# A change to a kernel

A Trainium2 kernel in raw Bass. Each change is traced through the code before it is run; then its result is given, and at the end why.

## The inputs

From the reference program:

~~~python
D_MODEL = 1024
BATCH = 1
SEQ = 256
DEPTH = 1
GLA_HEADS = 4
GLA_DK = 128
GLA_DV = 256
GLA_RANK = 16
GLA_TAU = 16.0
GLA_CHUNK = 64
GLA_QK = GLA_HEADS * GLA_DK
GLA_V = GLA_HEADS * GLA_DV
SGU_GROUPS = 8
SGU_CH = D_MODEL // SGU_GROUPS
SGU_W = SGU_GROUPS * SGU_CH
SGU_CHUNK = 128
PEER_HEADS = 8
PEER_NKEYS = 128
PEER_NEXP = PEER_NKEYS * PEER_NKEYS
PEER_DQ = 256
PEER_TOPK = 16
PEER_BLOCK = 128
EPS = 1e-6
IN_SIZES = (GLA_QK, GLA_QK, GLA_V, GLA_V, GLA_RANK, SGU_W, SGU_W, D_MODEL, D_MODEL)
IN_WIDTH = sum(IN_SIZES)
IN_SPLITS = [int(s) for s in np.cumsum(IN_SIZES)[:-1]]
DEPTH_2 = 2
GRID_W = 64
CTX_LEN = 256
ROPE_THETA = 10000.0
Q_BLOCK = 128
MLA_HEADS = 4
MLA_Q_RANK = 256
MLA_KV_RANK = 128
MLA_NOPE = 64
MLA_ROPE = 32
MLA_V = 64
DIFF_HEADS = 4
DIFF_QK = 32
DIFF_V = 2 * DIFF_QK
GQA_HEADS = 8
GQA_KV_HEADS = 2
GQA_DIM = 64
GQA_GROUP = GQA_HEADS // GQA_KV_HEADS
MIX_WIDTH = MLA_HEADS * MLA_V + DIFF_HEADS * DIFF_V + GQA_HEADS * GQA_DIM
def setup_inputs(seed=0):
    out = dict(first_inputs(seed))
    for name, value in second_inputs(seed + 1).items():
        if name != "x":
            out[name + "_2"] = value
    return out
def setup_inputs(seed=0):
    import zlib
    import numpy as np
    out = dict(_drawn_inputs(seed))
    spreads = {}
    factors = {'b_ada': 4.124,
     'norm1_w': 8.0,
     'w_alpha_up': 2.741,
     'b_alpha': 8.0,
     'gla_norm_w': 8.0,
     'sgu_ln_w': 8.0,
     'sgu_ln_b': 8.0,
     'sgu_b': 8.0,
     'norm2_w': 8.0,
     'peer_w_q': 8.0,
     'peer_keys1': 8.0,
     'peer_keys2': 8.0,
     'peer_down': 8.0,
     'peer_up': 8.0,
     'final_norm_w': 2.899,
     'g_attn_pre_2': 2.919,
     'g_mla_q_2': 8.0,
     'g_mla_kv_2': 6.572,
     'lambda_q2_2': 4.18,
     'lambda_k2_2': 7.059,
     'g_diff_sub_2': 24.616,
     'g_gqa_q_2': 8.0,
     'g_gqa_k_2': 8.0,
     'g_ffn_post_2': 2.893,
     'g_attn_post_2': 4.615,
     'lambda_q1_2': 8.0,
     'lambda_k1_2': 8.0}
    for name, (base, spread) in spreads.items():
        noise = np.random.default_rng([zlib.crc32(name.encode()), seed]).standard_normal(out[name].shape)
        drawn = base * np.exp(spread * noise) if base else spread * noise
        out[name] = __import__('jax').numpy.asarray(drawn.astype(out[name].dtype))
    for name, factor in factors.items():
        out[name] = (out[name] * factor).astype(out[name].dtype)
    return out
~~~

## The kernel

This version passes the check below. Parts that the changes do not touch are left out, as marked.

~~~python
import itertools
from contextlib import ExitStack
import numpy as np
import concourse.bass as bass
from concourse import mybir
ALU = mybir.AluOpType
ACT = mybir.ActivationFunctionType
AX = mybir.AxisListType
F32 = mybir.dt.float32
F32R = mybir.dt.float32r
U32 = mybir.dt.uint32
P = 128
EPS = 1e-6
D = 1024
# ... lines 15 to 20 left out
NF = 22
# ... lines 22 to 39 left out
class Points:
# ... lines 41 to 50 left out
    def up(self, name, by, keys):
        sem = self.sem(name)
        self.count[name] += by
        for k in keys:
            self.known[k] = (name, self.count[name])
        return sem, by
    def at(self, *key):
        return self.known.get(key, ("start", 1)) if self.counting else self.known[key]
class Engine:
# ... lines 60 to 62 left out
    def wait_ge(self, *at):
        for p in at:
            if p is not None and self.passed.get(p[0], 0) < p[1]:
                self.passed[p[0]] = p[1]
                self.e.wait_ge(self.points.sem(p[0]), p[1])
    def up(self, *keys):
        name = self.name + "_" + self.stage
        sem, by = self.points.up(name, 1, keys)
        self.own = (name, self.points.count[name])
        return sem, by
# ... lines 73 to 83 left out
def chunk_keys(step):
# ... lines 85 to 96 left out
    if kind == "pd" or (kind == "pe" and a[1] == 0):
        return [("peer", a[0], (0, 1024))]
    if kind == "pu":
        return [("peer", a[0], (1024, 2048))]
    if kind == "pj":
# ... lines 102 to 105 left out
    if kind == "fh":
        return [("ffn", a[0], 2 * a[2] + a[3], (0, 1024))]
# ... lines 108 to 112 left out
def qkv_steps(l, s, full):
    t = (l, s, "a")
    out = [("nT", t, i, k) for i in range(2) for k in range(2)]
    out += [("pj", l, s, 7)] + [("pj", l, s, 0)] * full + [("scl", l, s, "k")] + [("scl", l, s, "q")] * full
    out += [("pj", l, s, j) for j in ((4, 5, 6) if full else (6,))]
    out += [("lr1", l, s, "k"), ("lr2", l, s, "k", 0), ("lr2", l, s, "k", 1), ("kpe", l, s)]
    out += [(n, l, s) for n in ("gn_a", "gn_b", "gn_c", "gn_d")]
    out += [("tr", l, s, "ka", i) for i in range(2)] + [("pj", l, s, 3)]
    if full:
        out += [("lr1", l, s, "q"), ("lr2", l, s, "q", 0), ("lr2", l, s, "q", 1), ("qpe", l, s)]
    out += [("tr", l, s, n, i) for n in (("kk", "pg", "qa") if full else ("kk",)) for i in range(2)]
    out += [("pj", l, s, j) for j in ((1, 2) if full else (2,))]
    return out + [("rd", l, s)] + [("tr", l, s, "pd", i) for i in range(2)]
def qkv_diff_first(l, s):
# ... lines 127 to 137 stand in the diff
UNITS = make_units()
def head_of(n):
    return UNITS[n][1] + {1: 0, 0: 4, 2: 8}[UNITS[n][0]]
def attend_steps(l, s):
    out = []
    for n in range(48):
# ... lines 144 to 150 left out
        out += [("dq", l, s)] * (n == 24) + [("df_a", l, s)] * (n == 25) + [("df_b", l, s)] * (n == 28) + [("dT", l, s)] * (n == 31)
# ... lines 152 to 159 left out
def ffn_steps(l, s):
    out = []
    for j in range(NF + LAG):
        out += [("fh", l, s, j, 0)] * (j < NF) + [("fz", l, s, j - 1)] * (1 <= j <= NF)
        out += [("fh", l, s, j, 1), ("fs", l, s, j)] * (j < NF) + [("fy", l, s, j - LAG)] * (j >= LAG)
    return out + [("fo", l, s), ("an_a", l, s, "f"), ("an_b", l, s, "f")]
COST = {"nT": 0.5, "pj": 5.8, "lr1": 0.6, "lr2": 1.0, "tr": 0.6, "as": 1.0, "at": 0.5, "av": 1.5,
        "op": 5.8, "fh": 2.9, "fy": 2.8, "pd": 2.9, "pu": 2.8, "scl": 0.5, "rd": 1.0,
        "norm_a": 3.0, "norm_b": 4.0, "norm_k": 3.0, "an_a": 3.0, "an_b": 4.0, "peer_out": 3.0, "ada": 1.5}
def weave(a, b):
    cost = lambda steps: [COST.get(s[0], 0.3) for s in steps]
    ca, cb = cost(a), cost(b)
    ta, tb = sum(ca), sum(cb)
    out, i, j, da, db = [], 0, 0, 0.0, 0.0
    while i < len(a) or j < len(b):
        if j == len(b) or (i < len(a) and da / ta <= db / tb):
            out.append(a[i])
            da += ca[i]
            i += 1
        else:
            out.append(b[j])
            db += cb[j]
            j += 1
    return out
def make_plan():
    first, l0, l1 = ("ada",), ("ada2", 0), ("ada2", 1)
    fill = ada_steps(first, range(16, 48)) + [("A2",)]
    late = ada_steps(l0, range(16)) + [("mods", 0, "a")] + ada_steps(l0, range(16, 48))
    last = ada_steps(l1, range(48))
    plan = [("sil",)] + ada_steps(first, range(6)) + [("norm_a", "h1")] + ada_steps(first, range(6, 12))
    plan += [("norm_b", "h1")] + ada_steps(first, range(12, 16)) + [("A1",), ("mix_in",)]
    plan += [("nT", "h1", i, k) for i in range(2) for k in range(2)] + [("alr",)]
    plan += [("qk", j) for j in range(4)] + [("z",)]
# ... lines 193 to 200 left out
    mix += [("sgu", i, j) for i in range(2) for j in range(2)]
    mix += [("r", j) for j in range(1, 4)] + [("ga", j) for j in range(4)] + [("gb", j) for j in range(4)]
    among = {"v": (1, 1, 0, 1), "sv": (1, 0, 2, 2), "r": (2, 2, 2, 2), "ga": (2, 2, 2, 2), "gb": (2, 2, 2, 2)}
    for step in mix:
        plan.append(step)
# ... lines 206 to 212 stand in the diff
        return got
    early = [("pe", j, q) for j in range(NA) for q in range(4)]
    def soon(k, parts=4):
        got, early[:] = early[:k * parts], early[k * parts:]
        return got
    plan += [("top_in",), ("norm_a", "h2"), ("norm_b", "h2")]
    plan += [("nT", "h2", i, k) for i in range(2) for k in range(2)]
    for h in range(8):
        plan += [("wq", h)] + [("t16", h - 1, 0)] * (h > 0) + soon(1, 2) + [("t16", h - 1, 1)] * (h > 0) + soon(1, 2)
        plan += [("sc", h)]
    plan += soon(1) + [("t16", 7, 0)] + soon(1) + [("t16", 7, 1), ("IF",)]
    for i in range(2):
        plan += [("cand", i)] + soon(2)
        for q in range(4):
            plan += [("top2", i, q)] + soon(3 if q < 3 else 2)
        for q, tiles in enumerate((2, 2, 2, 2, 1, 1)):
            plan += [("pick", i, q)] + soon(tiles)
        plan += [("selT", i)]
    rest, n = len(early), 0
    plan += [("oh", 0), ("oh", 1), ("oh", 2)]
    for t in range(128):
        plan += [("g", t)] + [("oh", t + 3)] * (t + 3 < 128)
        while n < rest and (n + 1) * 128 <= (t + 1) * rest:
            plan += soon(1, 1)
            n += 1
    peer = [("pm", SEQ[0])]
    def tile(kind, k, given):
        return [(kind, SEQ[k])] if given else []
    for k in range(P + LAG):
        kept = k < NA
        peer += tile("pl", k + 2, k + 2 < NA) + tile("pd", k, NA <= k < P)
        peer += tile("pm", k + 1, k + 1 < NA) + tile("ph", k - 1, NA < k <= P)
        peer += tile("pu", k - LAG, k >= LAG)
        peer += tile("ph", k, kept) + tile("pm", k, NA <= k < P)
        peer += [("sil2", 0)] * (k == 2) + [("sil3", 0)] * (k == 6)
# ... lines 248 to 275 stand in the diff
ORDER, CHUNKS = [], {}
for _step in PLAN:
    _keys = chunk_keys(_step)
    CHUNKS[_step] = list(range(len(ORDER), len(ORDER) + len(_keys)))
    ORDER += _keys
IS_SPLIT = [k[0] not in ("ada", "ada2") for k in ORDER]
# ... lines 282 to 286 left out
def program(nc, dram, out_d, xs_d, as_d, vec_d, T):
    with ExitStack() as st:
# ... lines 289 to 298 left out
        MOD, AB, ST = sb("MOD", 240), sb("AB", 176), sb("ST", 320)
        TMP, HID = sb("TMP", 2816), sb("HID", 256)
        R = sb("R", 28672)
# ... lines 302 to 309 left out
        ident, iota = con["ident"], con["iota"]
# ... lines 311 to 325 left out
        def ps(*key):
            return bk[T.bank.get(key, 0)][:, :]
# ... lines 328 to 331 left out
        crow, crow2 = TMP[:, 0:1024], TMP[:, 768:2816]
        def modulation(n):
            m, b = ORDER[n][:-2], ORDER[n][-2]
            if m == ("ada",):
                return ("crow",), [(crow, MOD[:, b:b + 1])]
            l, both = m[1], m[1] == 0 or b < 16
# ... lines 338 to 350 stand in the diff
        for l in range(2):
            for s in range(2):
                m = MOD[:, 48 + 96 * l + 48 * s:96 + 96 * l + 48 * s]
                n = 16 * (2 + 4 * l + 2 * s)
                mods[(l, s)] = dict(m=m, A=AB[:, n:n + 8], ga=AB[:, n + 8:n + 16], FA=AB[:, n + 16:n + 24],
                                    gf=AB[:, n + 24:n + 32], B=m[:, 0:8], FB=m[:, 24:32])
# ... lines 357 to 363 left out
        qT, kT, vt = room(1024), room(1024), room(2048)
# ... lines 365 to 372 left out
        S = [room(1024) for _ in range(3)]
        o = room(2048)
        qd, ki, kt, xn = z, eA, la, big
        vt3, sv3, xn3 = v2(vt, 2), v2(sv, 2), v2(xn, 2)
        G16 = Gc.rearrange("p (c t) -> p c t", t=64)
        ktT4 = ktT.rearrange("p (i h k) -> p i h k", i=2, h=4)
        gB1 = lnw
        spot["n"] = 0
        keys = room(256)
# ... lines 382 to 401 left out
        gB2, fn, yb = R[:, L0:L0 + 1024], R[:, L0 + 1024:L0 + 2048], R[:, L0 + 2048:L0 + 3072]
# ... lines 403 to 424 left out
        QS = {}
# ... lines 426 to 456 left out
        def turned(l, s, n, i):
# ... lines 458 to 535 left out
        def sync_program(e):
            sp = Engine(e, "sp", T)
            for n, key in enumerate(ORDER):
# ... lines 539 to 543 left out
                e.dma_start(raw(n), source(key)).then_inc(*T.up(f"raw{n % NRAW}", 16, [("raw", n)]))
            out3 = out_d.rearrange("b (i p) d -> p (b i) d", p=P)
            for i in range(2):
                sp.wait_ge(T.at("x3" if i else "x3a", 1, 0, "f"))
                e.dma_start(out3[:, i, :], LX[0][:, i, :]).then_inc(*T.up(f"d_out{i}", 16, [("stored", i)]))
            sp.wait_ge(T.at("stored", 0), T.at("stored", 1), T.at("saved"))
        @block.gpsimd
        def gpsimd_program(e):
            pool = Engine(e, "pool", T)
            def load(name, out, in_):
                e.dma_start(out, in_).then_inc(*T.up("d_" + name, 16, [(name,)]))
            def power(out, a, n, *key):
                pool.wait_ge(T.at("rs_a", *key))
                e.tensor_tensor(out, a, con["half"][:, 0:n], ALU.pow).then_inc(*pool.up(("rs_p",) + key))
            def mask(ap, pattern, start, cm, *keys):
                e.affine_select(out=ap, in_=ap, compare_op=ALU.is_ge, fill=0.0, base=start, pattern=pattern,
                                channel_multiplier=cm).then_inc(*pool.up(*keys))
            def sil():
                load("x", X3, dram["x"].rearrange("b (i p) d -> p (b i) d", p=P))
                load("walr", walr, dram["walr"][:, :])
                load("wau", wau[0:16, :], dram["wau"][:, :])
                pool.wait_ge(T.at("cons"))
            def sil2(l):
                if l == 0:
# ... lines 568 to 574 stand in the diff
                power(r, ss, 2, "norm", t)
            def mix_in():
                pool.wait_ge(T.at("A1"))
                for name, d, at in (("gws", gws, 0), ("lnw", lnw, 1024), ("lnb", lnb, 2048)):
                    load(name, d, dram["rows"][at:at + 1024].partition_broadcast(P))
                load("sgw", sgw, dram["sgw"][:, :])
                e.memset(msk, 1.0).then_inc(*pool.up())
                pool.wait_ge(pool.own)
                e.memset(msk.rearrange("p (a b) -> p a b", b=64)[:, :, 0:1], 0.0).then_inc(*pool.up(("msk",)))
# ... lines 584 to 593 left out
                    power(stat(12, 2), stat(10, 2), 2, "ln")
            def on():
                power(stat(24, 8), stat(16, 8), 8, "on")
            def top_in():
                pool.wait_ge(T.at("x1", 3), T.at("full", ("wout", 3)))
                load("keys", keys, dram["keys"][:, :])
# ... lines 600 to 613 stand in the diff
            def gB(l, s, k):
                pool.wait_ge(T.at("full", ("av", l, s, 5)) if k == "a" else T.at("scaled", ("op", l, s, 3)))
                row_of((l, s, k), QS[(l, s)]["gB"])
                if k == "a":
                    for n in ("A", "B"):
# ... lines 619 to 624 stand in the diff
                load("fn", fn, dram["rows"][3072:4096].partition_broadcast(P))
            def nT(t, i, k):
                if (i, k) == (1, 1) and t[2:] == ("a",):
                    l, s = t[:2]
                    q = QS[(l, s)]
                    pool.wait_ge(T.at("hT", t, 1), T.at("full", ("nT", t, 1, 1)))
# ... lines 631 to 633 left out
            def scl(l, s, n):
                off = 56 if n == "k" else 62
                power(stat(off + 2, 2, s), stat(off, 2, s), 2, "scl", l, s, n)
            def gn_a(l, s):
# ... lines 638 to 643 left out
            steps = {"vt": turn_rows, "gB": gB, "sil": sil, "sil2": sil2, "norm_a": norm, "norm_k": norm, "mix_in": mix_in, "AT": at_, "ln": ln, "on": on,
                     "top_in": top_in, "c_in": c_in, "nT": nT, "scl": scl, "gn_a": gn_a,
# ... lines 646 to 651 left out
        def scalar_program(e):
            act = Engine(e, "act", T)
            def A(out, in_, func, *points, bias=0.0, scale=1.0, accum=None):
                if accum is None:
                    ins = e.activation(out, in_, func, bias=bias, scale=scale)
                else:
                    ins = e.activation(out, in_, func, bias=bias, scale=scale, accum_out=accum)
                ins.then_inc(*act.up(*points))
# ... lines 660 to 675 left out
                A(Hs[0][:, 4 * k:4 * k + 4, i * P:(i + 1) * P], v2(ps(*key), 4), ACT.Copy, ("turned",) + key)
            def sil_():
                e.dma_start(crow, dram["rows"][4736:5760].partition_broadcast(P)).then_inc(*T.up("d_crow", 16, [("crow_in",)]))
                e.dma_start(cols[:, :], dram["cols"][:, :]).then_inc(*T.up("d_cols", 16, [("cols",)]))
                e.dma_start(cons[:, :], dram["cons"][:, :]).then_inc(*T.up("d_cons", 16, [("cons",)]))
# ... lines 681 to 692 left out
            def nT(t, i, k):
# ... lines 694 to 699 left out
                if k == 0:
                    key = ("nT", t, i, 0)
                    act.wait_ge(T.at("full", key), {"h1": T.at("A1"), "h2": T.at("A2")}.get(t) or T.at("mods", t[0], t[2]))
# ... lines 703 to 794 left out
            def hidden_hi(key):
# ... lines 796 to 799 left out
                A(hid(key)[0], hid_act(key), ACT.Copy, ("hh", key))
            def hidden_free(key):
                n, slots = hidden[key], 4 if key[0] == "peer" else 3
                if n >= slots:
                    act.wait_ge(T.at("hl", hids[n - slots]))
            def pe_(j, q):
# ... lines 806 to 815 left out
                e.dma_start(as_d[j], a).then_inc(*T.up(f"d_keep{j % 2}", 16, [("kept", j)]))
            def pl(j):
                act.wait_ge(T.at("kept", j), T.at("full", ("g", 63)))
                hidden_free(("peer", j))
                e.dma_start(hid_act(("peer", j)), as_d[j]).then_inc(*T.up(f"d_again{hidden[('peer', j)] % 4}", 16, [("gelu", j)]))
            def ph(j):
                hidden_hi(("peer", j))
            def pd(j):
                key = ("peer", j)
                act.wait_ge(T.at("full", ("pd", j)))
# ... lines 826 to 834 stand in the diff
                    act.wait_ge(T.at("lam0", l))
                    A(stat(18 + 4 * l, 2, 1), stat(16 + 4 * l, 2, 1), ACT.Exp, ("lam1", l))
            def pj(l, s, j):
                key, q = ("pj", l, s, j), QS[(l, s)]
                act.wait_ge(T.at("full", key))
                p2 = v2(ps(*key), 2)
                if j == 7:
                    A(q["PM3"][:, :, 256:416], v2(ps(*key)[:, 0:320], 2), ACT.Copy, ("out", key))
                elif j == 0:
                    A(q["PM3"][:, :, 0:256], p2, ACT.Copy, ("out", key))
                elif j in (4, 5):
                    if (l, s) != (1, 1):
                        act.wait_ge(T.at("full", ("tr", l, s, "pd", 1)))
                    A(q["PG3"][:, :, (j - 4) * 256:(j - 3) * 256], p2, ACT.Copy, ("out", key))
                elif j == 6:
                    A(q["PG3"][:, :, 512:640], p2[:, :, 0:128], ACT.Copy)
                    A(q["VV3"][:, :, 512:640], p2[:, :, 128:256], ACT.Copy, ("out", key))
                elif j == 3:
                    A(q["VV3"][:, :, 256:512], p2, ACT.Copy, ("out", key))
                else:
                    if (l, s) == (1, 1):
                        act.wait_ge(T.at("kk", l, s))
                    A(q["PD3"][:, :, (j - 1) * 256:j * 256], p2, ACT.Copy, ("out", key))
            def scl(l, s, n):
                kc, src3 = low(l, s, n)[:2]
                act.wait_ge(T.at("out", ("pj", l, s, 7 if n == "k" else 0)))
                off = 56 if n == "k" else 62
                squares(src3, stat(off, 2, s), QS[(l, s)]["aT"][:, 0:kc * P], ("sq", l, s, n))
            def lr1(l, s, n):
                kc, _, gcol = low(l, s, n)[:3]
# ... lines 865 to 867 left out
                if n == "q":
                    act.wait_ge(T.at("full", ("lr2", l, s, "k", 1)))
                for k in range(kc):
                    A(aT3[:, k, :], ps(*key)[:, k * 256:(k + 1) * 256], ACT.Identity, ("out", key), scale=gcol[:, k:k + 1])
            def lr2(l, s, n, i):
                if n == "q":
                    key = ("lr2", l, s, n, i)
                    act.wait_ge(T.at("full", key), T.at("full", ("tr", l, s, "ka", 1)))
                    A(QS[(l, s)]["KA"][:, i * 384:(i + 1) * 384], ps(*key)[:, 0:384], ACT.Copy, ("out", key))
            def tr_(l, s, n, i):
                key = ("tr", l, s, n, i)
                _, rows, dst = turned(l, s, n, i)
# ... lines 880 to 890 left out
            def at(l, s, n):
                key, W = ("at", l, s, n), 256 if s else 512
                g, i = head_of(n), UNITS[n][2]
                act.wait_ge(T.at("full", key))
                if g >= 2:
                    act.wait_ge(T.at("pv", l, s, g - 2))
                A(weights_t(l, s, g)[:, :, i * P:(i + 1) * P], v2(ps(*key)[:, 0:W], W // P), ACT.Copy, ("out", key))
# ... lines 898 to 900 left out
                A(H[s][0][:, block_of(p), :], ps(*key)[:, 0:256], ACT.Copy, ("turned",) + key)
# ... lines 902 to 905 left out
            def dT(l, s):
                key = ("dT", l, s)
                act.wait_ge(T.at("full", key))
                A(H[s][0][:, 2:4, :], v2(ps(*key), 2), ACT.Copy, ("turned",) + key)
# ... lines 910 to 959 left out
        def vector_program(e):
            dve = Engine(e, "dve", T)
            def tt(out, a, b, op, *points):
                e.tensor_tensor(out, a, b, op).then_inc(*dve.up(*points))
            def ts(out, a, s1, s2, op0, op1, *points):
                if op1 is None:
                    e.tensor_scalar(out, a, s1, None, op0).then_inc(*dve.up(*points))
                else:
                    e.tensor_scalar(out, a, s1, s2, op0, op1).then_inc(*dve.up(*points))
            def stt(out, a, s, b, op0, op1, *points):
                e.scalar_tensor_tensor(out=out, in0=a, scalar=s, in1=b, op0=op0, op1=op1).then_inc(*dve.up(*points))
            def cp(out, a, *points):
                e.tensor_copy(out, a).then_inc(*dve.up(*points))
            def rsum(out, a, op, *points):
                e.tensor_reduce(out, a, AX.X, op).then_inc(*dve.up(*points))
# ... lines 975 to 980 left out
            def times_c(n):
# ... lines 982 to 984 left out
                for k, (c, total) in enumerate(sums):
                    last = k == len(sums) - 1
# ... lines 987 to 989 left out
                    e.tensor_tensor_reduce(out=raw(n) if last else spare[n in in_ext], in0=raw(n), in1=c, scale=1.0, scalar=0.0,
                                           op0=ALU.mult, op1=ALU.add, accum_out=total).then_inc(*dve.up(("times" if last else "spare", n)))
# ... lines 992 to 1001 left out
            def turn_lo(key, Hs, i, k, *points):
                c = slice(i * P, (i + 1) * P)
                dve.wait_ge(T.at("turned", *key))
# ... lines 1005 to 1029 left out
            def top16(lists):
                first, dropped, second = [], [], []
                for vals, vo, io, work in lists:
                    e.max(vo[:, 0:8], vals).then_inc(*dve.up())
                    first.append(dve.own)
                for (vals, vo, io, work), at in zip(lists, first):
                    dve.wait_ge(at)
                    e.match_replace(work, vo[:, 0:8], vals, NEG).then_inc(*dve.up())
                    dropped.append(dve.own)
                for vals, vo, io, work in lists:
                    e.max_index(io[:, 0:8], vo[:, 0:8], vals).then_inc(*dve.up())
                for (vals, vo, io, work), at in zip(lists, dropped):
                    dve.wait_ge(at)
                    e.max(vo[:, 8:16], work).then_inc(*dve.up())
                    second.append(dve.own)
                for (vals, vo, io, work), at in zip(lists, second):
                    dve.wait_ge(at)
                    e.max_index(io[:, 8:16], vo[:, 8:16], work).then_inc(*dve.up())
# ... lines 1048 to 1091 left out
            def norm_b(t):
                n, (a, r, y) = NORM[t], ss_of(t)
                newton(r, y, a, "norm", t)
                for i in range(2):
# ... lines 1096 to 1098 left out
                    elif t in ROWNORM:
                        dve.wait_ge(T.at("row", t + ("B",)))
# ... lines 1101 to 1104 left out
            def nT(t, i, k):
# ... lines 1106 to 1113 left out
                dve.wait_ge(T.at("full", key), {"h1": T.at("A1"), "h2": T.at("A2")}.get(t) or T.at("mods", t[0], t[2]))
                for m in range(4):
                    ts(ht3[:, 4 + m, c], ps(*key)[:, m * P:(m + 1) * P], n["A"][:, 4 + m:5 + m], n["B"][:, 4 + m:5 + m],
                       ALU.mult, ALU.add, ("nT1", t, i), ("out", key))
# ... lines 1118 to 1136 left out
            def decay(n):
# ... lines 1138 to 1143 left out
                elif n == 2:
# ... lines 1145 to 1147 left out
                    for h in range(4):
                        s = slice(h * 256, (h + 1) * 256)
                        e.tensor_tensor_scan(Gc[:, s], msk, la[:, s], 0.0, ALU.mult, ALU.add).then_inc(*dve.up(("G",)))
# ... lines 1151 to 1205 left out
                mean_eps(so, 256, "on")
# ... lines 1207 to 1226 left out
            def merge(i):
# ... lines 1228 to 1231 left out
            def wout(j):
                key, cs = ("wout", j), slice(j * 256, (j + 1) * 256)
                y = v2(v2(xn, 4)[:, j, :], 2)
                dve.wait_ge(T.at("full", key), T.at("gB1", j // 2))
# ... lines 1236 to 1257 left out
            def pick(i, q):
# ... lines 1259 to 1278 left out
                elif q == 4:
# ... lines 1280 to 1283 left out
                    e.reciprocal(sm, sm).then_inc(*dve.up())
# ... lines 1285 to 1322 left out
            def peer_out():
                for c in range(4):
                    i, h = c // 2, c % 2
                    s, key = slice(h * 512, (h + 1) * 512), ("py", c)
                    dve.wait_ge(T.at("full", ("py",)), T.at("row", "peer"), T.at("x3"), dve.own)
# ... lines 1328 to 1330 left out
            def scl(l, s, n):
# ... lines 1332 to 1335 left out
                mean_eps(a, w, "scl", l, s, n)
# ... lines 1337 to 1340 left out
            def lr2(l, s, n, i):
# ... lines 1342 to 1347 left out
            def kpe(l, s):
                q = QS[(l, s)]
                dve.wait_ge(T.at("out", ("pj", l, s, 7)))
# ... lines 1351 to 1354 left out
            def heads(l, s):
                nh = 10 - QS[(l, s)]["n0"]
                return QS[(l, s)]["hd"], nh, stat(68, 2 * nh, s), stat(88, 2 * nh, s), stat(108, 2 * nh, s)
            def gn_a(l, s):
                hd, nh, ss, r, y = heads(l, s)
                sq4 = (R[:, 16324:16580] if (l, s) == (1, 1) else DS[s][:, 0:2 * nh * 64]).rearrange("p (i n d) -> p i n d", i=2, n=nh)
                dve.wait_ge(T.at("out", ("pj", l, s, 6)), dve.own)
# ... lines 1362 to 1366 left out
            def gn_b(l, s):
# ... lines 1368 to 1377 left out
            def gn_c(l, s):
# ... lines 1379 to 1381 left out
            def gn_d(l, s):
# ... lines 1383 to 1389 left out
            def qpe(l, s):
                if s == 0:
                    dve.wait_ge(T.at("out", ("lr2", l, s, "q", 1)))
                    rope(QS[(l, s)]["KA4"][:, :, :, 64:96], con["cosS"], con["sinS"], 4, 16, DS[s], ("qa", l, s))
            def rd(l, s):
                if s == 0:
                    dve.wait_ge(T.at("out", ("pj", l, s, 2)))
# ... lines 1397 to 1406 left out
            def nm(l, s, n):
# ... lines 1408 to 1412 left out
                e.reciprocal(r, r).then_inc(*dve.up())
# ... lines 1414 to 1421 left out
            def ao(l, s, p):
                key = ("av", l, s, p)
                dve.wait_ge(T.at("turned", *key))
                tt(H[s][1][:, block_of(p), :], ps(*key)[:, 0:256], H[s][0][:, block_of(p), :].bitcast(F32), ALU.subtract,
                   ("out", key))
            def df_a(l, s):
                key, d, sq, sd = ("avd", l, s), QS[(l, s)]["Yd"], DS[s][:, 0:512], stat(136, 8, s)
                first = QS[(l, s)]["RS"][:, 0:16].rearrange("p (n u) -> p n u", u=2)[:, :, 0]
                by_tile = stat(144, 8, s).rearrange("p (h i) -> p i h", i=2).unsqueeze(3).to_broadcast([P, 2, 4, 64])
                e.reciprocal(stat(144, 8, s), first).then_inc(*dve.up())
# ... lines 1432 to 1447 left out
            def dT(l, s):
                key = ("dT", l, s)
                dve.wait_ge(T.at("turned", *key))
# ... lines 1451 to 1512 left out
        def tensor_program(e):
            pe = Engine(e, "pe", T)
            held, turn = {}, {}
            def take(key, rotation):
                n = turn.get(rotation, 0)
                turn[rotation] = n + 1
                b = rotation[n % len(rotation)]
                if b in held:
                    pe.wait_ge(*([T.at("squared", held[b]), T.at("scaled", held[b])] if held[b][0] == "fy" else
                                 [T.at("out", held[b])]))
                held[b], T.bank[key] = key, b
                return bk[b][:, :]
            def mm(out, lhsT, rhs, start, stop, *points):
                ins = e.matmul(out, lhsT, rhs, start=start, stop=stop, skip_group_check=True)
                if points:
                    ins.then_inc(*pe.up(*points))
            def blocks(b, srcs, rows, *points):
                for n, a in enumerate(srcs):
                    ins = e.transpose(b[0:rows, n * P:(n + 1) * P], a, ident)
                    if n == len(srcs) - 1:
                        ins.then_inc(*pe.up(*points))
            def tok(key, b, Hs, n):
                chunks = CHUNKS[key]
                for c, m in enumerate(chunks):
# ... lines 1537 to 1539 left out
                    for i in range(2):
                        for k in range(4):
                            hs = [h[:, 4 * c + k, i * P:(i + 1) * P] for h in Hs]
                            for q, (x, y) in enumerate(pairs(hs, [v[:, k, :] for v in w])):
                                last = i == 1 and k == 3 and q == 2
# ... lines 1545 to 1547 left out
            def feat(m, out, Hs, *points, ks=range(8)):
# ... lines 1549 to 1551 left out
                for k in ks:
                    for q, (x, y) in enumerate(pairs([v[:, k, :] for v in w], [h[:, k, :] for h in Hs])):
                        last = k == 7 and q == 2
# ... lines 1555 to 1565 left out
            MIX, GATE, EARLY = (0, 1, 2, 3, 4, 5), (2, 3, 4, 5), (6, 7)
            PROJ = {(0, 1): (6, 7), (0, 0): (5, 7), (1, 0): (4, 7), (1, 1): (6, 7)}
# ... lines 1568 to 1581 left out
            def alr():
                b = take(("alr",), MIX)
                pe.wait_ge(T.at("walr_lo"), T.at("hT", "h1", 1))
                for k in range(8):
                    for q, (x, y) in enumerate(pairs([w[:, 16 * k:16 * k + 16] for w in walr2], [h[:, k, :] for h in H[0]])):
                        last = k == 7 and q == 2
# ... lines 1588 to 1616 left out
            def S_(c, j):
                b = take(("S", c, j), MIX)
                rows = slice(64 * (c % 2), 64 * (c % 2) + 64)
# ... lines 1620 to 1646 left out
            def gB1_(h):
                pe.wait_ge(T.at("A2"))
# ... lines 1649 to 1660 left out
            def sc(h):
                key, q = ("sc", h), qh[h % 2]
                b = take(key, MIX)
                pe.wait_ge(T.at("out", ("wq", h)), T.at("keys"))
# ... lines 1665 to 1673 left out
            def g(n):
                key = ("g", n // 2)
                b = ps(*key) if n % 2 else take(key, GATE)
                o1 = v2(TMP[:, (n % 3) * 512:(n % 3) * 512 + 256], 2)
                o2 = v2(TMP[:, (n % 3) * 512 + 256:(n % 3) * 512 + 512], 2)
# ... lines 1679 to 1683 left out
            def second_product(key, m, banks, first, last, *points):
                hi, lo = split(m)
                pe.wait_ge(T.at("hh", key), T.at("hl", key), T.at("hi", m), T.at("lo", m))
                for i in range(2):
                    for h in range(2):
                        xs = [x[:, i * P:(i + 1) * P] for x in hid(key)]
                        ys = [y[:, h * 512:(h + 1) * 512] for y in (hi, lo)]
                        for q, (x, y) in enumerate(pairs(xs, ys)):
                            end = i == 1 and h == 1 and q == 2
                            mm(banks[2 * i + h], x, y, first and q == 0, last and q == 2,
                               *((("used", m), ("second", key)) + points if end else ()))
            def pe_(j, q):
                b = take(("pe", j), EARLY) if q == 0 else ps("pe", j)
                feat(CHUNKS[("pe", j, 0)][0], b[:, 0:256], H[0], ("full", ("pe", j)), ks=range(2 * q, 2 * q + 2))
            def pd(j):
                b = take(("pd", j), (4, 5))
                feat(CHUNKS[("pd", j)][0], b[:, 0:256], H[0], ("full", ("pd", j)))
            def pu(j):
                if j == SEQ[0]:
                    for c in range(4):
                        take(("py", c), (c,))
# ... lines 1705 to 1711 stand in the diff
            def pj(l, s, j):
                key = ("pj", l, s, j)
                b = take(key, PROJ[(l, s)])
                pe.wait_ge(T.at("hT", (l, s, "a"), 1))
                tok(key, b, H[s], 160 if j == 7 else 256)
            def lr1(l, s, n):
                kc, src3 = low(l, s, n)[:2]
                key, w = ("lr1", l, s, n), kc * P
                b = take(key, PROJ[(l, s)])
                pe.wait_ge(T.at("scl", l, s, n))
                for i in range(2):
                    src = QS[(l, s)]["aT"][:, 512 + i * w:512 + (i + 1) * w] if n == "k" else src3[:, i, :]
                    for k in range(kc):
                        ins = e.transpose(b[:, k * 256 + i * P:k * 256 + (i + 1) * P], src[:, k * P:(k + 1) * P], ident)
                        if i == 1 and k == kc - 1:
                            ins.then_inc(*pe.up(("full", key)))
            def lr2(l, s, n, i):
                kc, _, _, wb, w = low(l, s, n)
                key = ("lr2", l, s, n, i)
                aT3 = v2(QS[(l, s)]["aT"][:, 0:kc * 256], kc)
                b = take(key, PROJ[(l, s)])
                pe.wait_ge(T.at("out", ("lr1", l, s, n)), T.at(("wkvb" if n == "k" else "wqb") + f"{l}{s}"))
                for k in range(kc):
                    mm(b[:, 0:w], aT3[:, k, i * P:(i + 1) * P], v2(wb, kc)[:, k, :], k == 0, k == kc - 1,
                       *((("full", key),) if k == kc - 1 else ()))
# ... lines 1737 to 1743 stand in the diff
                key, (qa, ks) = ("as", l, s, n), score_in(l, s, n)
                b = take(key, SCORE[(l, s)])
                if n in (0, 16, 24):
                    kt, qt = {0: ("pd", "pd"), 16: ("ka", "qa"), 24: ("kk", "pg")}[n]
                    pe.wait_ge(*[T.at("out", ("tr", l, k, kt, 1)) for k in (0, 1)[s:]], T.at("out", ("tr", l, s, qt, 1)))
                for m, k in enumerate(ks):
                    mm(b[:, m * 256:(m + 1) * 256], qa, k, True, True, *((("full", key),) if m == len(ks) - 1 else ()))
            def at(l, s, n):
                key = ("at", l, s, n)
                b = take(key, SCORE[(l, s)])
                pe.wait_ge(T.at("nm", l, s, n))
                blocks(b, [row(l, s, n)[:, k * P:(k + 1) * P] for k in range(2 if s else 4)], P, ("full", key))
            def av(l, s, g):
                vals, pt, last = value_in(l, s, g), weights_t(l, s, g), 1 if s else 3
                if g in (0, 4, 8):
                    made = {0: ("pj", 3), 4: ("lr2", "k", 1), 8: ("pj", 6)}[g]
# ... lines 1760 to 1763 left out
                b = ps(*key) if g % 2 else take(key, VALUE[(l, s)][:1] if g < 4 else VALUE[(l, s)][::-1])
                r = slice(64 * (g % 2), 64 * (g % 2) + 64)
                for k, v in enumerate(vals):
                    done = [("pv", l, s, g)] + [("full", key)] * (g % 2)
                    mm(b[r, 0:256], v, pt[:, k, :], k == 0, k == last, *(done if k == last else ()))
            def dq(l, s):
                key, d = ("avd", l, s), v2(QS[(l, s)]["Yf"], 2)
                b = take(key, SCORE[(l, s)])
                pe.wait_ge(T.at("out", ("av", l, s, -1)))
                blocks(b, [d[:, k, i * P:(i + 1) * P] for i in range(2) for k in range(2)], P, ("full", key))
            def dT(l, s):
# ... lines 1775 to 1778 left out
            def op(l, s, j):
                b = take(("op", l, s, j), REST[(l, s)])
                pe.wait_ge(T.at("out", ("dT", l, s)), T.at("out", ("av", l, s, 5)))
# ... lines 1782 to 1819 left out
def kernel(**inputs):
# ... lines 1821 to 1835 left out
    rows = np.concatenate(
# ... lines 1837 to 1845 left out
    qa, kva, dq, dk, dv, gq, gk, gv = [w2[:, :, o2[n]:o2[n + 1]] for n in range(8)]
    w2r = np.concatenate([qa, dq, dk, dv, gq, gk, gv], axis=2)
    ffn = np.concatenate([a["w_ffn_gate_2"].reshape(2, D, NF, 1, P), a["w_ffn_up_2"].reshape(2, D, NF, 1, P)],
# ... lines 1849 to 1871 left out
        "ffn": np.stack([tiles(ffn[l], P) for l in range(2)]),
# ... lines 1873 to 1875 left out
    def make(points):
# ... lines 1877 to 1882 left out
        vec = nc.dram_tensor("vec", (2, 168, P), F32, kind="Internal").ap()
# ... lines 1884 to 1891 left out
~~~

## The check

Each version is built for the chip and then run in the instruction-level simulator with its race detector on. The run must end, and the outputs must be finite and agree with the reference within bounds. A version can fail by a data race, a semaphore race, a deadlock, NaN or inf, wrong values, a read of memory that it has not written, or a refusal by the build. The simulator fills memory that was never written with NaN and refuses most reads of bytes that still belong to an earlier tile. The race detector takes semaphore waits and drains, with what follows from them, as order. Queue order serves between TensorE's matmuls and transposes, except in the row-tile case below; on another engine it does not order a compute instruction's write after an earlier compute instruction's read, whatever the distance. It also counts as data races, when nothing orders them, two engines on one PSUM bank and 32-partition quadrant, reads included; two matmuls from different row tiles of one tiling mode into one bank and quadrant; and two Pool instructions in which different Q7 cores both read or both write the same 16 partitions, the cores being counted from each operand's start partition. A wait on an engine's compute instruction covers its earlier compute instructions. Most reads of SBUF or PSUM bytes last written under another tensor's name are refused, padding included.

## Change 1, to the kernel above

~~~diff
--- before.py
+++ after.py
@@ -127,11 +127,18 @@
     t = (l, s, "a")
     first = [("nT", t, i, k) for i in range(2) for k in range(2)] + [("pj", l, s, 1), ("pj", l, s, 2), ("rd", l, s)]
     first += [("pj", l, s, 3)] + [("tr", l, s, "pd", i) for i in range(2)]
-    rest = [("pj", l, s, 7), ("pj", l, s, 4), ("scl", l, s, "k"), ("pj", l, s, 5), ("lr1", l, s, "k"), ("pj", l, s, 6)]
-    rest += [("lr2", l, s, "k", i) for i in range(2)] + [("gn_a", l, s), ("pj", l, s, 0), ("scl", l, s, "q"), ("kpe", l, s)]
-    rest += [("gn_b", l, s)] + [("tr", l, s, "ka", i) for i in range(2)] + [("lr1", l, s, "q"), ("gn_c", l, s)]
-    rest += [("lr2", l, s, "q", i) for i in range(2)] + [("gn_d", l, s), ("qpe", l, s)]
-    return first, rest + [("tr", l, s, n, i) for n in ("kk", "pg", "qa") for i in range(2)]
+    rest = [("pj", l, s, 7), ("pj", l, s, 4), ("scl", l, s, "k"), ("pj", l, s, 5), ("lr1", l, s, "k")]
+    heads = [("tr", l, s, n, i) for n in ("kk", "pg") for i in range(2)]
+    keys = [("lr2", l, s, "k", i) for i in range(2)] + [("kpe", l, s)]
+    turned = [("tr", l, s, "ka", i) for i in range(2)]
+    queries = [("lr2", l, s, "q", i) for i in range(2)] + [("qpe", l, s)]
+    if s:
+        rest += [("pj", l, s, 6)] + keys + [("gn_a", l, s), ("pj", l, s, 0), ("scl", l, s, "q")] + turned
+        rest += [("gn_b", l, s), ("lr1", l, s, "q")] + queries + [("gn_c", l, s), ("gn_d", l, s)]
+        return first, rest + heads + [("tr", l, s, "qa", i) for i in range(2)], []
+    rest += [("pj", l, s, 0)] + keys + [("scl", l, s, "q"), ("pj", l, s, 6)] + turned + [("lr1", l, s, "q"), ("gn_a", l, s)]
+    rest += queries + [("gn_b", l, s)] + [("tr", l, s, "qa", i) for i in range(2)]
+    return first, rest, [("gn_c", l, s), ("gn_d", l, s)] + heads
 def make_units():
     out = [(1, h, i, u) for h in range(4) for i in range(2) for u in range(2)]
     return out + [(k, h, i, 1) for k, heads in ((0, 4), (2, 8)) for h in range(heads) for i in range(2)]
@@ -206,7 +213,7 @@
         if step[0] in among:
             n = among[step[0]][step[1]]
             plan, fill = plan + fill[:n], fill[n:]
-    plan += fill + [("merge", 0), ("merge", 1)] + [("gB1", h) for h in range(2)]
+    plan += fill + [("merge", 0), ("merge", 1)] + [("gB1", h) for h in range(2)] + [("vt", "peer")]
     plan += [("mT", i, h) for i in range(2) for h in range(2)] + [("wout", j) for j in range(4)]
     def take(k):
         got, late[:] = late[:k], late[k:]
@@ -248,28 +255,29 @@
         peer += take(k >= 10 and (k % 5 == 0 if k < NA else k > 102 or k % 2 == 0))
     cut = peer.index(("pd", 102))
     ctx = [("c_in",), ("lam",), ("norm_a", (0, 1, "a")), ("norm_b", (0, 1, "a"))]
-    first1, others1 = qkv_diff_first(0, 1)
+    first1, others1, _ = qkv_diff_first(0, 1)
     ctx += first1
-    peer += late + [("mods", 0, "f"), ("vt", 0)]
+    peer += late + [("mods", 0, "f")]
     plan += peer[:cut] + weave(peer[cut:], ctx)
     chain = [("peer_out",), ("norm_a", "fin"), ("norm_b", "fin"), ("norm_a", (0, 0, "a")), ("norm_b", (0, 0, "a"))]
     rows, rows1 = attend_steps(0, 0), attend_steps(0, 1)
     mla, mla1 = rows.index(("as", 0, 0, 16)), rows1.index(("as", 0, 1, 16))
-    first, others = qkv_diff_first(0, 0)
+    first, others, heads = qkv_diff_first(0, 0)
+    gqa = rows.index(("as", 0, 0, 24))
     plan += weave(chain + first, weave(others1, rows1[:mla1]) + rows1[mla1:])
-    plan += weave(others, rows[:mla]) + rows[mla:-16] + [("sil2", 1)] + rows[-16:]
+    plan += [("vt", 0)] + weave(others, rows[:mla]) + weave(heads, rows[mla:gqa]) + rows[gqa:-16] + [("sil2", 1)] + rows[-16:]
     side = out_steps(0, 1)[:3] + [("sil3", 1)] + out_steps(0, 1)[3:] + pre_steps(0, 1) + weave(ffn_steps(0, 1), last[:24])
     plan += weave(out_steps(0, 0) + pre_steps(0, 0), side) + [("mods", 1, "a")]
     kv1 = qkv_steps(1, 1, False)
-    ffn = weave(ffn_steps(0, 0)[:-3], last[24:]) + [("mods", 1, "f"), ("vt", 1)]
+    ffn = weave(ffn_steps(0, 0)[:-3], last[24:]) + [("mods", 1, "f")]
     plan += ffn[:60] + weave(ffn[60:], [("norm_k", (1, 1, "a")), ("norm_b", (1, 1, "a"))] + kv1[:4])
     chain = [("fo", 0, 0), ("an_a", 0, 0, "f"), ("an_b", 0, 0, "f"), ("norm_k", (1, 0, "a")), ("norm_b", (1, 0, "a"))]
-    first, others = qkv_diff_first(1, 0)
+    first, others, heads = qkv_diff_first(1, 0)
     plan += chain[:1] + kv1[4:5] + chain[1:2] + kv1[5:6] + chain[2:3] + kv1[6:7] + chain[3:] + kv1[7:-2] + first[:5]
     plan += kv1[-2:] + first[5:]
     rows = attend_steps(1, 0)
-    mla = rows.index(("as", 1, 0, 16))
-    plan += weave(others, rows[:mla]) + rows[mla:]
+    mla, gqa = rows.index(("as", 1, 0, 16)), rows.index(("as", 1, 0, 24))
+    plan += [("vt", 1)] + weave(others, rows[:mla]) + weave(heads, rows[mla:gqa]) + rows[gqa:]
     return plan + out_steps(1, 0) + pre_steps(1, 0) + ffn_steps(1, 0) + [("done",)]
 SEQ = [NA - 2, NA - 1] + list(range(NA - 2)) + list(range(NA, P))
 PLAN = make_plan()
@@ -338,13 +346,14 @@
             return ("crow2", l), [(crow2[:, s * 1024:(s + 1) * 1024], MOD[:, 48 + 96 * l + 48 * s + b:49 + 96 * l + 48 * s + b])
                                   for s in ((1, 0) if both else (0,))]
         ROWNORM = {(0, 0, "f"): 17088, (0, 1, "f"): 13188, (1, 0, "f"): 17088}
-        turned_mod = {0: MOD[:, 40:144], 1: MOD[:, 144:192]}
+        turned_mod = {"peer": MOD[:, 40:48], 0: MOD[:, 48:144], 1: MOD[:, 144:192]}
+        vec_at = {"peer": TMP[:, 1024:1152], 0: TMP[:, 2560:2688], 1: TMP[:, 2560:2688]}
         turned_ab = {0: AB[:, 32:96], 1: AB[:, 96:128]}
-        VECS = {"peer": (0, 0)}
+        VECS = {"peer": (1, 160)}
         for l in range(2):
             for s in range(2):
                 VECS[(l, s, "a")], VECS[(l, s, "f")] = (l, 112 + 32 * s), (l, 128 + 32 * s)
-                VECS[(l, s, "f", "A")], VECS[(l, s, "f", "B")] = (l, 120 + 32 * s), (l, 48 * s + 24 + (0 if l else 8))
+                VECS[(l, s, "f", "A")], VECS[(l, s, "f", "B")] = (l, 120 + 32 * s), (l, 48 * s + 24)
         first_ctx = PLAN.index(("norm_b", (0, 1, "a")))
         in_ext = {CHUNKS[s][0] for s in PLAN[:first_ctx] if s[0] == "ada"}
         mods = {}
@@ -568,7 +577,7 @@
                     pool.wait_ge(T.at("full", ("g", 63)), T.at("kept", NA - 3), T.at("hl", ("peer", NA - 2)),
                                  T.at("hl", ("peer", NA - 1)))
                 else:
-                    pool.wait_ge(T.at("out", ("dT", 0, 0)))
+                    pool.wait_ge(T.at("out", ("dT", 0, 0)), T.at("vm", 0), T.at("vec", 0))
                 load(f"crow2_{l}", crow2, dram["rows"][5760:7808].partition_broadcast(P))
             def norm(t):
                 ss, r, _ = ss_of(t)
@@ -600,14 +609,16 @@
                 e.dma_start(xs_d[:, :], X).then_inc(*T.up("d_xs", 16, [("saved",)]))
             def turn_rows(l):
                 pool.wait_ge(T.at("out", ("vt", l)))
-                n, m = turned_mod[l].shape[1], turned_ab[l].shape[1]
-                e.dma_start(vec_d[l, 0:n, :], TMP[0:n, 2560:2688]).then_inc(*T.up(f"d_mod{l}", 16, [("vm", l)]))
+                n = turned_mod[l].shape[1]
+                if l == "peer":
+                    e.dma_start(vec_d[1, 160:168, :], vec_at[l][0:n, :]).then_inc(*T.up("d_peer", 16, [("vec", "peer")]))
+                    return
+                m = turned_ab[l].shape[1]
+                e.dma_start(vec_d[l, 0:n, :], vec_at[l][0:n, :]).then_inc(*T.up(f"d_mod{l}", 16, [("vm", l)]))
                 e.dma_start(vec_d[l, 104:104 + m, :], TMP[0:m, 2688:2816]).then_inc(*T.up(f"d_ab{l}", 16, [("vec", l)]))
-                if l == 0:
-                    row_of("peer", gB2)
             def row_of(key, dst):
                 l, a = VECS[key]
-                pool.wait_ge(T.at("vm", l), T.at("vec", l))
+                pool.wait_ge(*[T.at("vec", "peer")] if key == "peer" else [T.at("vm", l), T.at("vec", l)])
                 name = "d_row" + "_".join(str(k) for k in key)
                 e.dma_start(dst, vec_d[l, a:a + 8, :].rearrange("k p -> (k p)").partition_broadcast(P)).then_inc(
                     *T.up(name, 16, [("row", key)]))
@@ -619,6 +630,7 @@
                         row_of((l, s, "f", n), NORM[(l, s, "f")][n + "r"])
             def c_in():
                 pool.wait_ge(T.at("mul", ("peer", 99)), T.at("saved"))
+                row_of("peer", gB2)
                 load("x3", R[:, 0:2048], xs_d[:, :])
                 load("xc", LX[1], dram["ctx"].rearrange("b (i p) d -> p (b i) d", p=P))
                 load("srow", srow, dram["rows"][4096:4736].partition_broadcast(P))
@@ -826,9 +838,12 @@
                 hidden_free(key)
                 A(hid_act(key), ps("pd", j)[:, 0:256], ACT.Gelu, ("out", ("pd", j)), ("gelu", j))
             def turn_rows(l):
-                key, n, m = ("vt", l), turned_mod[l].shape[1], turned_ab[l].shape[1]
+                key, n = ("vt", l), turned_mod[l].shape[1]
                 act.wait_ge(T.at("full", key))
-                A(TMP[0:n, 2560:2688], ps(*key)[0:n, 0:P], ACT.Copy)
+                A(vec_at[l][0:n, :], ps(*key)[0:n, 0:P], ACT.Copy, ("out", key))
+                if l == "peer":
+                    return
+                m = turned_ab[l].shape[1]
                 A(TMP[0:m, 2688:2816], ps(*key)[0:m, P:2 * P], ACT.Copy, ("out", key))
             def lam():
                 for l in range(2):
@@ -1705,7 +1720,11 @@
                 second_product(("peer", j), CHUNKS[("pu", j)][0], [ps("py", c) for c in range(4)], j == SEQ[0], j == P - 1,
                                *((("full", ("py",)),) if j == P - 1 else ()))
             def turn_rows(l):
-                b = take(("vt", l), (6, 7))
+                b = take(("vt", l), MIX if l == "peer" else PROJ[(l, 0)])
+                if l == "peer":
+                    pe.wait_ge(T.at("A2"))
+                    e.transpose(b[0:8, 0:P], turned_mod[l], ident).then_inc(*pe.up(("full", ("vt", l))))
+                    return
                 pe.wait_ge(T.at("mods", l, "f"))
                 e.transpose(b[0:turned_mod[l].shape[1], 0:P], turned_mod[l], ident)
                 e.transpose(b[0:turned_ab[l].shape[1], P:2 * P], turned_ab[l], ident).then_inc(*pe.up(("full", ("vt", l))))
@@ -1737,7 +1756,7 @@
             def tr_(l, s, n, i):
                 key = ("tr", l, s, n, i)
                 srcs, rows, _ = turned(l, s, n, i)
-                b = take(key, PROJ[(l, s)])
+                b = take(key, PROJ[(l, s)][:1] if s == 0 and n in ("kk", "pg") else PROJ[(l, s)])
                 pe.wait_ge(turned_after(l, s, n))
                 blocks(b, srcs, rows, ("full", key))
             def as_(l, s, n):
~~~

### Trace

1. The diff, in order.
 - `qkv_diff_first` returns three lists. For s=0, `pj 0` moves before `lr2 k`, and `gn_c`, `gn_d` and `tr kk/pg` become a separate list.
 - `make_plan` adds `("vt","peer")` after `gB1`, moves `("vt",0)` and `("vt",1)` later, and weaves `heads` into rows mla..gqa.
 - `turned_mod` gains "peer" (MOD 40:48) and layer 0 becomes MOD 48:144. `vec_at` is new, with TMP 1024:1152 for "peer". The `VECS` rows change.
 - Pool: `sil2(1)` gains waits; `turn_rows("peer")` issues a DMA on `d_peer`; the `row_of` wait splits; `c_in` loads `gB2`.
 - ACT and PE get the "peer" branch of `turn_rows`, and its banks become MIX or PROJ.
 - `tr_` for kk/pg with s=0 takes only the first PROJ bank.

2. DRAM rows of `vec` (2,168,P). Layer 0 writes rows 0:96 and 104:168. Layer 1 writes 0:48 and 104:136. Peer writes layer 1 rows 160:168. None overlap. FB of (0,s) sits at MOD 48+48s+24, so relative to 48 it is row 48s+24, matching the new B entry. For (1,0) the base is 144 and the row is 24, which also matches. `(0,1,"f")` reads layer 0 rows 160:168, inside AB's 64 rows. `(1,1,"f")` would share row 160 of layer 1, but no (1,1) f row is requested by the printed plan. Indices are sound.

3. Peer transpose on PE. The input is MOD[:,40:48], the output b[0:8,0:128]: eight rows of 512 bytes in one bank, legal. `pe.wait_ge(T.at("A2"))` stands before it. `("A2",)` ends `fill`, after the last `ada` chunk. What A2 writes is left out, but `gB1_` uses the same wait. The bank comes from `take(..., MIX)`, which waits for the holder's `out`; ACT gives `("out", key)` for the peer key. This closes.

4. PROJ banks for `vt 0`: (5,7), through `take`, which waits on the holder of either bank. In the heads weave the restriction to `[:1]` gives bank 5 for (0,0) and 4 for (1,0). Could a transpose land between an even `av` and its odd partner in a bank? `VALUE` is left out, but the restriction keeps these transposes off bank 7. Nothing printed contradicts it.

5. Lifetime of the peer staging bytes. ACT writes `vec_at[l][0:n, :]`, which is TMP[0:8,1024:1152]. Pool then waits `("out",("vt","peer"))` and issues `e.dma_start(vec_d[1, 160:168, :], ...)` with `d_peer` +16 as `("vec","peer")`. Who next writes those TMP bytes, and is that writer ordered after the DMA's read?
 - `g(n)` reads o1 = TMP[(n%3)*512 : +256]. For n=0 that is 0:256, for n=1 it is 512:768, for n=2 it is 1024:1280. So `oh 2` writes TMP 1024:1280, over the staging bytes.
 - `sil2(0)` loads `crow2` = TMP[:,768:2816], over them again, from the Pool queue.
 - The waits of `sil2(0)` are `full g 63`, `kept NA-3` and two `hl` points. None is `vec peer`.

6. Where is `("vec","peer")` waited on? The key and the semaphore `d_peer` are both new, so no unchanged line can name them. The only printed wait is in `row_of("peer", gB2)`, called from `c_in` after `mul peer 99`. In the plan `oh 2` stands before the g loop and `sil2 0` at k==2 of the peer list; `c_in` comes in `ctx`, woven from `pd 102` on. Both overwrites thus precede the only wait.

7. Could something else order them? `keys` and later loads have their own semaphores. The Trainium skill's DMA page says that DMAs through the same queue are not ordered in completion and that only the completion semaphore gives order. Waiting for Pool's later instructions covers the issue of this DMA, not its landing. By contrast `sil2(1)` received `T.at("vm", 0), T.at("vec", 0)` for exactly this kind of hazard on TMP 2560:2816. The peer DMA read of TMP 1024:1152 is left open against `oh 2` and `crow2_0`.

8. `gB2` load in `c_in`: it stands after `mul peer 99` and `saved`. Its consumer `peer_out` waits `T.at("row","peer")`. `row_of` waits `vec peer` before reading DRAM. The read of DRAM is ordered after its write.

9. The s=0 reorder and `aT`. ACT's `scl q` waits only `("out",("pj",l,s,0))` and writes squares into `aT[:, 0:kc*P]`. PE's `lr2 k` reads `aT[:, 0:kc*256]`. Before, `pj 0` followed both `lr2 k` on PE, so its `full` covered those reads. Now for s=0 the order is `lr1 k, pj 0, lr2 k 0, lr2 k 1, kpe, scl q`, and `pj 0` covers neither. ACT's `lr2` does nothing for k. A woven attention step might give ACT a later PE wait in between, and `squares` is left out, so this is a second possible race. For s=1 `pj 0` still follows `lr2 k`, so it closes there.

10. `sil2(1)`: `vt 0` now stands ahead of `sil2 1`, so both keys exist before the wait, with no cycle. `lr1 q` still waits `full lr2 k 1`. `as 24` waits on `tr kk 1` and `tr pg 1`, both issued in the heads weave before `rows[gqa:]`. No deadlock is seen.

11. Weighing. Indices, banks and producers hold. The fault met first is the peer DMA's unordered read of TMP 1024:1152 against the later writes by `oh 2` and by the `crow2_0` load. It stands on every schedule, since no one waits on `d_peer` before them. The `aT` overwrite for s=0 is possible in addition. The values may well come out right, but the race detector is expected to report a data race.

Verdict before the run: it fails with a data race (chance of passing: 17 in 100).

### Result

The version passed the check. It also gave the right result on a Trainium2 chip.

## Why change 1 passed

A near version failed with a data race:

~~~text
RaceCondition: Single-core race (core 0)
WRITE(TMP) without proper synchronization with prior op READ(TMP) that updates d_mod0 to 16, but this WRITE only waited on d_mod0 >= 0. Both are SDMA packets (numbered per (queue, engine) ring, over the whole run, in the order their producers registered them): prior is packets on SWDGE queue 0 (qPoolDynamic) engines 0,1,2,3,4,5,6,7,8,9,10,11,12,13,14,15 (#20 on engine 0); current is packets on SWDGE queue 0 (qPoolDynamic) engines 0,1,2,3,4,5,6,7,8,9,10,11,12,13,14,15 (#22 on engine 0): the two DMAs spray these bytes over their engines differently (or the simulator does not know which engine mo [cut]
[cut]
~~~

From that version to this one:

~~~diff
--- before.py
+++ after.py
@@ -578,5 +578,5 @@
                                  T.at("hl", ("peer", NA - 1)))
                 else:
-                    pool.wait_ge(T.at("out", ("dT", 0, 0)))
+                    pool.wait_ge(T.at("out", ("dT", 0, 0)), T.at("vm", 0), T.at("vec", 0))
                 load(f"crow2_{l}", crow2, dram["rows"][5760:7808].partition_broadcast(P))
             def norm(t):
~~~

The easiest place to break is reuse of TMP after a staging DMA. ACT writes `vec_at["peer"]`, TMP 1024:1152, and Pool's `d_peer` DMA reads it. `g(2)` reads TMP 1024:1280, so `oh 2` must write there (its lines are left out); `crow2_0` writes TMP 768:2816.

`d_peer` is not waited on before either write. The order likely comes through the later `load("keys", keys, ...)` in `top_in`: same Pool queue, 128 partitions, so 16 engines. The Trainium skill's DMA page says a semaphore write lands only after every earlier write from that engine, and that a completed later descriptor means earlier ones have finished reading. `sc` waits `T.at("keys")`; the selection, `oh` and `g` follow from it, and `sil2(0)` waits `("g", 63)`.

For layer 0, `crow2_1` overwrites TMP 2560:2816, which `d_mod0` and `d_ab0` read. The old `turn_rows(0)` called `row_of("peer", gB2)`, whose wait on `vm 0` and `vec 0` protected this on Pool. The change moves that call to `c_in`, where it waits only for `("vec", "peer")`, and moves `("vt", 0)` later. The near version waited only for `("dT", 0, 0)`; its message names a TMP write by a DMA on the Pool queue that "only waited on d_mod0 >= 0", and the one line that differs stands directly before the load of `crow2_1`. `T.at("vm", 0), T.at("vec", 0)` closes it. That the chip would fail without it was not run.

The trace in hindsight. Steps 6 and 7 went wrong. Step 6 assumed that only a wait naming `("vec","peer")` could cover the DMA. Step 7 used half of the Trainium skill's DMA page: two DMAs on a queue are not ordered by issue, but a full wait on a later one spread over all 16 engines covers the earlier read. The printed `load("keys", keys, dram["keys"][:, :])` after `("vt", "peer")`, with `pe.wait_ge(T.at("out", ("wq", h)), T.at("keys"))`, pointed to it, though the lines that lead from `sc` to `oh` are left out. Step 11's "on every schedule" falls with this.

Step 7 cited the new wait in `sil2(1)` without asking which earlier wait it replaces, namely the one on `vm 0` and `vec 0` inside the old `row_of("peer", gB2)`.

Step 9's second fault was not reported. The passing code has the same order of `lr2 k` and `scl q`. The likely cover is an attention step that `weave` puts between them, whose `full` ACT waits for; that and `squares` cannot be settled from the print.

To carry over. When a change moves or removes a DMA whose wait also guarded a staging buffer, list the later writers of those bytes and find each one's wait. Count a full wait on a later DMA of the same queue that uses all 16 engines as covering the earlier read.
